# MoE packed token tiles: the SiLU gating, the `sg` staging tiles and the transpose in `Unit.act_gate`, `act_up` and `turn`

A Trainium2 kernel in Tile, reviewed for correctness before it was run.

## The reference

~~~python
import functools
import jax, jax.numpy as jnp
from jax import lax
import numpy as np
D_MODEL = 1024
BATCH = 1
SEQ = 256
DEPTH = 2
HEAD_DIM = 64
N_MOBA_HEADS = 8
N_FOX_HEADS = 8
N_ATTN_HEADS = N_MOBA_HEADS + N_FOX_HEADS
ATTN_WIDTH = N_ATTN_HEADS * HEAD_DIM
ROPE_DIMS = HEAD_DIM // 4
ROPE_THETA = 500000.0
MOBA_BLOCK = 256
MOBA_TOPK = 3
MOBA_QCHUNK = 64
FOX_QBLOCK = 128
FOX_BIAS_MEAN = 2.0
D_RNN = 1280
N_RNN_BLOCKS = 10
RNN_BLOCK_W = D_RNN // N_RNN_BLOCKS
CONV_WIDTH = 4
RG_C = 8.0
D_FF = 2816
N_EXPERTS = 8
TOP_K = 2
D_EXPERT = 3584
MOE_BLOCK = 256
N_EVEN_LAYERS = (DEPTH + 1) // 2
N_ODD_LAYERS = DEPTH // 2
NORM_EPS = 1e-6
kernel_name = "hybrid_moba_fox_rglru_moe"
def rms_norm(x, g):
    xf = x.astype(jnp.float32)
    y = xf * lax.rsqrt(jnp.mean(xf * xf, axis=-1, keepdims=True) + NORM_EPS)
    return (y * g.astype(jnp.float32)).astype(x.dtype)
def apply_partial_rope(x, pos):
    half = ROPE_DIMS // 2
    inv_freq = jnp.power(ROPE_THETA, -jnp.arange(half, dtype=jnp.float32) / half)
    ang = pos.astype(jnp.float32)[:, None] * inv_freq[None, :]
    cos, sin = jnp.cos(ang), jnp.sin(ang)
    x1 = x[..., :half].astype(jnp.float32)
    x2 = x[..., half:ROPE_DIMS].astype(jnp.float32)
    rot = jnp.concatenate([x1 * cos - x2 * sin, x2 * cos + x1 * sin], axis=-1).astype(x.dtype)
    return jnp.concatenate([rot, x[..., ROPE_DIMS:]], axis=-1)
def moba_attention(q, k, v):
    b, h, s, dh = q.shape
    n_blk = -(-s // MOBA_BLOCK)
    s_pad = n_blk * MOBA_BLOCK
    pad = ((0, 0), (0, 0), (0, s_pad - s), (0, 0))
    q, k, v = (jnp.pad(t, pad) for t in (q, k, v))
    k_blocks = k.reshape(b, h, n_blk, MOBA_BLOCK, dh)
    v_blocks = v.reshape(b, h, n_blk, MOBA_BLOCK, dh)
    k_mean = jnp.mean(k_blocks.astype(jnp.float32), axis=3)
    q_block_id = jnp.arange(s_pad) // MOBA_BLOCK
    gate = jnp.einsum('bhsd,bhnd->bhsn', q.astype(jnp.float32), k_mean)
    fully_past = jnp.arange(n_blk)[None, :] < q_block_id[:, None]
    gate = jnp.where(fully_past, gate, -jnp.inf)
    k_sel = min(MOBA_TOPK, n_blk)
    _, sel = lax.top_k(gate, k_sel)
    n_chunks = s_pad // MOBA_QCHUNK
    q_chunks = q.reshape(b, h, n_chunks, MOBA_QCHUNK, dh).transpose(2, 0, 1, 3, 4)
    sel_chunks = sel.reshape(b, h, n_chunks, MOBA_QCHUNK, k_sel).transpose(2, 0, 1, 3, 4)
    scale = HEAD_DIM ** -0.5
    gather = jax.vmap(jax.vmap(lambda blocks, idx: blocks[idx]))
    def one_chunk(args):
        ci, q_c, sel_c = args
        q_start = ci * MOBA_QCHUNK
        blk = q_start // MOBA_BLOCK
        k_own = lax.dynamic_index_in_dim(k_blocks, blk, axis=2, keepdims=False)
        v_own = lax.dynamic_index_in_dim(v_blocks, blk, axis=2, keepdims=False)
        q_pos = q_start + jnp.arange(MOBA_QCHUNK)
        k_pos = blk * MOBA_BLOCK + jnp.arange(MOBA_BLOCK)
        s_own = jnp.einsum('bhqd,bhkd->bhqk', q_c, k_own, preferred_element_type=jnp.float32) * scale
        s_own = jnp.where(k_pos[None, :] <= q_pos[:, None], s_own, -jnp.inf)
        k_g = gather(k_blocks, sel_c)
        v_g = gather(v_blocks, sel_c)
        s_sel = jnp.einsum('bhqd,bhqnkd->bhqnk', q_c, k_g, preferred_element_type=jnp.float32) * scale
        s_sel = jnp.where((sel_c < blk)[..., None], s_sel, -jnp.inf)
        scores = jnp.concatenate([s_own, s_sel.reshape(b, h, MOBA_QCHUNK, k_sel * MOBA_BLOCK)], axis=-1)
        p = jax.nn.softmax(scores, axis=-1).astype(v.dtype)
        p_own = p[..., :MOBA_BLOCK]
        p_sel = p[..., MOBA_BLOCK:].reshape(b, h, MOBA_QCHUNK, k_sel, MOBA_BLOCK)
        return (jnp.einsum('bhqk,bhkd->bhqd', p_own, v_own)
                + jnp.einsum('bhqnk,bhqnkd->bhqd', p_sel, v_g))
    out = lax.map(one_chunk, (jnp.arange(n_chunks), q_chunks, sel_chunks))
    out = out.transpose(1, 2, 0, 3, 4).reshape(b, h, s_pad, dh)
    return out[:, :, :s]
def forgetting_attention(q, k, v, log_f):
    b, h, s, dh = q.shape
    cum = jnp.cumsum(log_f, axis=-1)
    n_qb = s // FOX_QBLOCK
    q_blocks = q.reshape(b, h, n_qb, FOX_QBLOCK, dh).transpose(2, 0, 1, 3, 4)
    cum_blocks = cum.reshape(b, h, n_qb, FOX_QBLOCK).transpose(2, 0, 1, 3)
    k_pos = jnp.arange(s)
    scale = HEAD_DIM ** -0.5
    def one_block(args):
        bi, q_b, cum_q = args
        q_pos = bi * FOX_QBLOCK + jnp.arange(FOX_QBLOCK)
        scores = jnp.einsum('bhqd,bhkd->bhqk', q_b, k, preferred_element_type=jnp.float32) * scale
        scores = scores + cum_q[..., :, None] - cum[:, :, None, :]
        scores = jnp.where(k_pos[None, :] <= q_pos[:, None], scores, -jnp.inf)
        p = jax.nn.softmax(scores, axis=-1).astype(v.dtype)
        return jnp.einsum('bhqk,bhkd->bhqd', p, v)
    out = lax.map(one_block, (jnp.arange(n_qb), q_blocks, cum_blocks))
    return out.transpose(1, 2, 0, 3, 4).reshape(b, h, s, dh)
def hybrid_attention_mixer(h, w_in, b_f, w_out):
    b, s, _ = h.shape
    proj = h @ w_in
    def to_heads(t):
        return t.reshape(b, s, N_ATTN_HEADS, HEAD_DIM).transpose(0, 2, 1, 3)
    q = to_heads(proj[..., :ATTN_WIDTH])
    k = to_heads(proj[..., ATTN_WIDTH:2 * ATTN_WIDTH])
    v = to_heads(proj[..., 2 * ATTN_WIDTH:3 * ATTN_WIDTH])
    f_logit = proj[..., 3 * ATTN_WIDTH:] + b_f
    pos = jnp.arange(s)
    q_m = apply_partial_rope(q[:, :N_MOBA_HEADS], pos)
    k_m = apply_partial_rope(k[:, :N_MOBA_HEADS], pos)
    o_moba = moba_attention(q_m, k_m, v[:, :N_MOBA_HEADS])
    log_f = jax.nn.log_sigmoid(f_logit.astype(jnp.float32)).transpose(0, 2, 1)
    o_fox = forgetting_attention(q[:, N_MOBA_HEADS:], k[:, N_MOBA_HEADS:], v[:, N_MOBA_HEADS:], log_f)
    o = jnp.concatenate([o_moba, o_fox], axis=1).transpose(0, 2, 1, 3).reshape(b, s, ATTN_WIDTH)
    return o @ w_out
def _linear_recurrence_combine(left, right):
    a_l, b_l = left
    a_r, b_r = right
    return a_l * a_r, a_r * b_l + b_r
def rglru_mixer(h, w_in, conv_w, conv_b, w_a, b_a, w_x, b_x, lam, w_out):
    b, s, _ = h.shape
    proj = h @ w_in
    gate_branch, u = proj[..., :D_RNN], proj[..., D_RNN:]
    u_pad = jnp.pad(u, ((0, 0), (CONV_WIDTH - 1, 0), (0, 0)))
    conv = conv_b
    for j in range(CONV_WIDTH):
        conv = conv + u_pad[:, j:j + s] * conv_w[j]
    ub = conv.reshape(b, s, N_RNN_BLOCKS, RNN_BLOCK_W)
    r = jax.nn.sigmoid(jnp.einsum('bsnc,ncd->bsnd', ub, w_a).reshape(b, s, D_RNN) + b_a)
    i = jax.nn.sigmoid(jnp.einsum('bsnc,ncd->bsnd', ub, w_x).reshape(b, s, D_RNN) + b_x)
    log_a = (-RG_C * r.astype(jnp.float32)) * jax.nn.softplus(-lam.astype(jnp.float32))
    a = jnp.exp(log_a)
    mult = jnp.sqrt(-jnp.expm1(2.0 * log_a))
    xin = mult * (i * conv).astype(jnp.float32)
    _, hs = lax.associative_scan(_linear_recurrence_combine, (a, xin), axis=1)
    y = jax.nn.gelu(gate_branch) * hs.astype(h.dtype)
    return y @ w_out
def swiglu(h, w_gate, w_up, w_down):
    return (jax.nn.silu(h @ w_gate) * (h @ w_up)) @ w_down
def moe_swiglu(h, w_router, b_router, w_gate, w_up, w_down):
    b, s, d = h.shape
    n_tok = b * s
    xt = h.reshape(n_tok, d)
    logits = (xt @ w_router).astype(jnp.float32) + b_router.astype(jnp.float32)
    top_logit, top_idx = lax.top_k(logits, TOP_K)
    gates = jax.nn.softmax(top_logit, axis=-1)
    n_asg = n_tok * TOP_K
    exp_flat = top_idx.reshape(-1).astype(jnp.int32)
    tok_flat = jnp.repeat(jnp.arange(n_tok, dtype=jnp.int32), TOP_K)
    gate_flat = gates.reshape(-1)
    order = jnp.argsort(exp_flat)
    exp_sorted = exp_flat[order]
    counts = jnp.zeros((N_EXPERTS,), jnp.int32).at[exp_flat].add(1)
    padded = ((counts + MOE_BLOCK - 1) // MOE_BLOCK) * MOE_BLOCK
    starts = jnp.cumsum(counts) - counts
    pends = jnp.cumsum(padded)
    pstarts = pends - padded
    dest = pstarts[exp_sorted] + (jnp.arange(n_asg, dtype=jnp.int32) - starts[exp_sorted])
    n_blocks = -(-n_asg // MOE_BLOCK) + N_EXPERTS
    cap = n_blocks * MOE_BLOCK
    slot_tok = jnp.zeros((cap,), jnp.int32).at[dest].set(tok_flat[order])
    slot_gate = jnp.zeros((cap,), gates.dtype).at[dest].set(gate_flat[order])
    block_starts = jnp.arange(n_blocks, dtype=jnp.int32) * MOE_BLOCK
    block_exp = jnp.minimum(jnp.searchsorted(pends, block_starts, side='right'), N_EXPERTS - 1)
    def one_block(args):
        tok, e = args
        xb = xt[tok]
        return (jax.nn.silu(xb @ w_gate[e]) * (xb @ w_up[e])) @ w_down[e]
    y_slots = lax.map(one_block, (slot_tok.reshape(n_blocks, MOE_BLOCK), block_exp))
    y_slots = y_slots.reshape(cap, d) * slot_gate[:, None].astype(y_slots.dtype)
    y = jax.ops.segment_sum(y_slots, slot_tok, num_segments=n_tok)
    return y.reshape(b, s, d)
def modulated_sublayer(x, fn, shift, scale, gate, g_pre, g_post):
    h = rms_norm(x, g_pre) * (1.0 + scale[:, None, :]) + shift[:, None, :]
    y = rms_norm(fn(h), g_post)
    return x + gate[:, None, :] * y
def setup_inputs(seed: int = 0) -> dict:
    key = jax.random.key(seed)
    ks = jax.random.split(key, 25)
    f32 = jnp.float32
    ne, no = N_EVEN_LAYERS, N_ODD_LAYERS
    def normal(k, shape, fan_in, gain=1.0):
        return jax.random.normal(k, shape, f32) * (gain * fan_in ** -0.5)
    def small(k, shape, s=0.02):
        return s * jax.random.normal(k, shape, f32)
    x = jax.random.normal(ks[0], (BATCH, SEQ, D_MODEL), f32)
    c = jax.random.normal(ks[1], (BATCH, D_MODEL), f32)
    w_ada = normal(ks[2], (DEPTH, D_MODEL, 6 * D_MODEL), D_MODEL, 0.5)
    b_ada = small(ks[3], (DEPTH, 6 * D_MODEL))
    norm_g = 1.0 + 0.05 * jax.random.normal(ks[4], (DEPTH, 4, D_MODEL), f32)
    attn_w_in = normal(ks[5], (ne, D_MODEL, 3 * ATTN_WIDTH + N_FOX_HEADS), D_MODEL)
    fox_b_f = FOX_BIAS_MEAN + 0.5 * jax.random.normal(ks[6], (ne, N_FOX_HEADS), f32)
    attn_w_out = normal(ks[7], (ne, ATTN_WIDTH, D_MODEL), ATTN_WIDTH)
    ffn_w_gate = normal(ks[8], (ne, D_MODEL, D_FF), D_MODEL)
    ffn_w_up = normal(ks[9], (ne, D_MODEL, D_FF), D_MODEL)
    ffn_w_down = normal(ks[10], (ne, D_FF, D_MODEL), D_FF)
    lru_w_in = normal(ks[11], (no, D_MODEL, 2 * D_RNN), D_MODEL)
    lru_conv_w = normal(ks[12], (no, CONV_WIDTH, D_RNN), CONV_WIDTH)
    lru_conv_b = small(ks[13], (no, D_RNN))
    lru_w_a = normal(ks[14], (no, N_RNN_BLOCKS, RNN_BLOCK_W, RNN_BLOCK_W), RNN_BLOCK_W)
    lru_b_a = small(ks[15], (no, D_RNN))
    lru_w_x = normal(ks[16], (no, N_RNN_BLOCKS, RNN_BLOCK_W, RNN_BLOCK_W), RNN_BLOCK_W)
    lru_b_x = small(ks[17], (no, D_RNN))
    a_pow = jax.random.uniform(ks[18], (no, D_RNN), f32, minval=0.9, maxval=0.999)
    a_base = a_pow ** (1.0 / RG_C)
    lru_lambda = jnp.log(a_base) - jnp.log1p(-a_base)
    lru_w_out = normal(ks[19], (no, D_RNN, D_MODEL), D_RNN)
    moe_w_router = normal(ks[20], (no, D_MODEL, N_EXPERTS), D_MODEL)
    moe_b_router = small(ks[21], (no, N_EXPERTS), 0.01)
    moe_w_gate = normal(ks[22], (no, N_EXPERTS, D_MODEL, D_EXPERT), D_MODEL)
    moe_w_up = normal(ks[23], (no, N_EXPERTS, D_MODEL, D_EXPERT), D_MODEL)
    moe_w_down = normal(ks[24], (no, N_EXPERTS, D_EXPERT, D_MODEL), D_EXPERT)
    return {"x": x, "c": c, "w_ada": w_ada, "b_ada": b_ada, "norm_g": norm_g,
            "attn_w_in": attn_w_in, "fox_b_f": fox_b_f, "attn_w_out": attn_w_out,
            "ffn_w_gate": ffn_w_gate, "ffn_w_up": ffn_w_up, "ffn_w_down": ffn_w_down,
            "lru_w_in": lru_w_in, "lru_conv_w": lru_conv_w, "lru_conv_b": lru_conv_b,
            "lru_w_a": lru_w_a, "lru_b_a": lru_b_a, "lru_w_x": lru_w_x, "lru_b_x": lru_b_x,
            "lru_lambda": lru_lambda, "lru_w_out": lru_w_out,
            "moe_w_router": moe_w_router, "moe_b_router": moe_b_router,
            "moe_w_gate": moe_w_gate, "moe_w_up": moe_w_up, "moe_w_down": moe_w_down}
def reference(x, c, w_ada, b_ada, norm_g, attn_w_in, fox_b_f, attn_w_out,
              ffn_w_gate, ffn_w_up, ffn_w_down, lru_w_in, lru_conv_w, lru_conv_b,
              lru_w_a, lru_b_a, lru_w_x, lru_b_x, lru_lambda, lru_w_out,
              moe_w_router, moe_b_router, moe_w_gate, moe_w_up, moe_w_down):
    cond = jax.nn.silu(c)
    for layer in range(DEPTH):
        i = layer // 2
        mod = cond @ w_ada[layer] + b_ada[layer]
        sh_m, sc_m, g_m, sh_f, sc_f, g_f = jnp.split(mod, 6, axis=-1)
        if layer % 2 == 0:
            mixer = functools.partial(hybrid_attention_mixer, w_in=attn_w_in[i], b_f=fox_b_f[i],
                                      w_out=attn_w_out[i])
            ffn = functools.partial(swiglu, w_gate=ffn_w_gate[i], w_up=ffn_w_up[i], w_down=ffn_w_down[i])
        else:
            mixer = functools.partial(rglru_mixer, w_in=lru_w_in[i], conv_w=lru_conv_w[i],
                                      conv_b=lru_conv_b[i], w_a=lru_w_a[i], b_a=lru_b_a[i],
                                      w_x=lru_w_x[i], b_x=lru_b_x[i], lam=lru_lambda[i],
                                      w_out=lru_w_out[i])
            ffn = functools.partial(moe_swiglu, w_router=moe_w_router[i], b_router=moe_b_router[i],
                                    w_gate=moe_w_gate[i], w_up=moe_w_up[i], w_down=moe_w_down[i])
        x = modulated_sublayer(x, mixer, sh_m, sc_m, g_m, norm_g[layer, 0], norm_g[layer, 1])
        x = modulated_sublayer(x, ffn, sh_f, sc_f, g_f, norm_g[layer, 2], norm_g[layer, 3])
    return x
_drawn_inputs = setup_inputs
def setup_inputs(seed=0):
    import zlib
    import numpy as np
    out = dict(_drawn_inputs(seed))
    spreads = {}
    factors = {'lru_b_a': 36.346, 'lru_b_x': 8.0, 'moe_b_router': 8.0, 'lru_conv_b': 2.928}
    for name, (base, spread) in spreads.items():
        noise = np.random.default_rng([zlib.crc32(name.encode()), seed]).standard_normal(out[name].shape)
        drawn = base * np.exp(spread * noise) if base else spread * noise
        out[name] = __import__('jax').numpy.asarray(drawn.astype(out[name].dtype))
    for name, factor in factors.items():
        out[name] = (out[name] * factor).astype(out[name].dtype)
    return out
~~~

## The kernel before

This version passed the check below.

Parts that the change does not touch are left out, as marked.

~~~python
from contextlib import ExitStack
import concourse.bass as bass
import concourse.tile as tile
from concourse.bass import ds
from concourse import mybir
from concourse._compat import with_exitstack
F32 = mybir.dt.float32
F32R = mybir.dt.float32r
BF16 = mybir.dt.bfloat16
U32 = mybir.dt.uint32
I32 = mybir.dt.int32
AF = mybir.ActivationFunctionType
ALU = mybir.AluOpType
AX = mybir.AxisListType
PSUM = bass.MemoryType.PSUM
P = 128
D = 1024
S = 256
KT = 8
EPS = 1e-6
NEG = -1.0e30
N_RNN = 10
N_EXP = 8
N_CH = 7
SUB = 1024
N_RAW = 6
N_SPLIT = 8
DENSE_AHEAD = 6
WARM = (14, 4, 2)
SM_SPEC = [
# ... lines 31 to 35 left out
SM = {}
# ... lines 37 to 40 left out
SM_COLS = _o
CAPS = [192, 128, 128, 64, 64, 64, 64]
# ... lines 43 to 62 left out
MOE_PHASES = moe_phases()
WIDE_FROM = MOE_PHASES.index((1, 0, 0))
WIDE_LAST = MOE_PHASES.index((1, N_CH - 1, 2))
# ... lines 66 to 108 left out
def trunk_kernel(ctx, tc, xin, cbc, sm_d, at_d, wd, wm, out, stage=9):
    nc = tc.nc
    ctx.enter_context(tc.manual_schedule())
    V, A, T, G, SY = nc.vector, nc.scalar, nc.tensor, nc.gpsimd, nc.sync
    const = ctx.enter_context(tc.tile_pool(name="const", bufs=1))
    raws = ctx.enter_context(tc.tile_pool(name="raws", bufs=N_RAW))
    hl = ctx.enter_context(tc.tile_pool(name="hl", bufs=1))
    tmp = ctx.enter_context(tc.tile_pool(name="tmp", bufs=2))
    ps = ctx.enter_context(tc.tile_pool(name="ps", bufs=1, space=PSUM))
    def bank(tag, bufs=1, dt=F32, shape=(P, 512)):
        return ps.tile(list(shape), dt, name=tag, tag=tag, bufs=bufs)
    def wbank():
        return bank("B", 4)
    x = const.tile([P, 2, D], F32, name="x")
    sm = const.tile([P, SM_COLS], F32, name="sm")
    pd = ExitStack()
    poolD = pd.enter_context(tc.tile_pool(name="poolD", bufs=1))
    cond = poolD.tile([P, D], F32, name="cond")
    modc = const.tile([P, 96], F32, name="modc")
    mhalf = const.tile([P, 2], F32, name="mhalf")
# ... lines 129 to 133 left out
    class Stream:
# ... lines 135 to 143 left out
        def load(s):
            while s.dma_at < len(s.pages):
                if s.live < N_RAW:
                    make = None
                    tiles = [raws.tile([P, 2 * SUB], F32, name="raw")]
                    s.live += 1
                elif s.spare:
                    make = s.spare.pop(0)
                    tiles = make[0]()
                else:
                    return
                src = s.pages[s.dma_at]()
                src = src if len(src.shape) == 2 else src.rearrange("a p c -> p (a c)")
                w = 2 * SUB // len(tiles)
                subs = [t[:, o:o + SUB] for t in tiles for o in range(0, w, SUB)]
                s.dma_at += 1
                if s.dma_at == len(s.pages):
                    tiles, w = subs, SUB
                for i, t in enumerate(tiles):
                    SY.dma_start(t, src[:, i * w:(i + 1) * w])
                s.raw[s.dma_at - 1] = make, subs
# ... lines 165 to 200 left out
        def pair(s, i, dt=F32, names=("raw", "raw")):
            return [hl.tile([P, SUB], dt, name=n, tag=f"{t}{i}") for n, t in zip(names, ("whi", "wlo"))]
# ... lines 203 to 264 left out
    def pre_mod(layer, sc, sh, gi, ab=None, c=slice(0, 8)):
        a, b = ab or [const.tile([P, 8], F32, name=n, bufs=1) for n in ("modA", "modB")]
# ... lines 267 to 274 left out
    def gate_cols(layer, which, gi):
        g = gcol["g"] = tmp.tile([P, 8], F32, name="gcol", bufs=1)
# ... lines 277 to 279 left out
    def gate_steps(pool, tag):
        g = gcol["g"]
        grow = rows["g"] = pool.tile([P, D], F32, name="grow", tag=tag, bufs=1)
        for h in range(2):
            b = wbank()
            for k in range(4):
                T.matmul(b[:, k * P:(k + 1) * P], g[:, h * 4 + k:h * 4 + k + 1].to_broadcast([P, P]),
                         ident, start=True, stop=True)
                yield
            A.activation(grow[:, h * 512:(h + 1) * 512], b, AF.Copy)
    def gate_rows():
        for _ in gate_steps(const, "grow"):
            pass
    def rstd(parts):
        v = tmp.tile([P, 1], F32, name="var", bufs=4)
        V.scalar_tensor_tensor(v, parts[:, 0:1], EPS, parts[:, 1:2], op0=ALU.add, op1=ALU.add)
        r = tmp.tile([P, 1], F32, name="rstd", bufs=4)
        G.tensor_tensor(r, v, mhalf[:, 0:1], op=ALU.pow)
        return r
    def sumsq(src_halves):
        parts = tmp.tile([P, 2], F32, name="parts", bufs=4)
        for h in range(2):
            sq = tmp.tile([P, 512], BF16, name="sq", bufs=1)
            A.activation(sq, src_halves[h], AF.Square, scale=1.0 / 32, accum_out=parts[:, h:h + 1])
        return parts
    def new_xs():
        return const.tile([P, 2, D], F32, name="xs", tag="xs", bufs=1)
# ... lines 307 to 312 left out
    def post_norm(tt, y):
        r = rstd(sumsq(y))
        yg = tmp.tile([P, D], F32, name="yg", bufs=1)
# ... lines 316 to 321 left out
    def transposes(xs, tt, banks):
        for k in range(KT):
            T.transpose(banks[k // 2][:, (k % 2) * 256 + tt * P:(k % 2) * 256 + (tt + 1) * P],
                        xs[:, tt, k * P:(k + 1) * P], ident)
    def split(hi, lo, v32, act=False):
        if act:
            A.activation(hi, v32, AF.Copy)
        else:
            V.tensor_copy(hi, v32)
        V.tensor_tensor(lo, v32, hi.bitcast(F32), op=ALU.subtract)
    def new_hT():
        return [const.tile([P, KT, S], F32R, name=n, tag=n, bufs=1) for n in ("hThi", "hTlo")]
    def make_hT(banks, a, b, pool, hT, ks=range(KT), act=False, bufs=2, keep=None):
        for k in ks:
            v32 = pool.tile([P, S], F32, name="v32", bufs=bufs)
            if keep is not None:
                keep[k] = v32
            A.activation(v32, banks[k // 2][:, (k % 2) * 256:(k % 2) * 256 + 256], AF.Identity,
                         scale=a[:, k:k + 1], bias=b[:, k:k + 1])
            split(hT[0][:, k], hT[1][:, k], v32, act)
        return hT
    def mm3(o, lh, ll, rh, rl, start, stop):
# ... lines 344 to 380 left out
    poolA = pa.enter_context(tc.tile_pool(name="poolA", bufs=1))
    qk, qk32 = {}, {}
    for j in range(8):
        for kind in "qk":
            qk[kind, j] = poolA.tile([P, S], F32, name=f"{kind}{j}")
    v32 = poolA.tile([P, 2, D], F32, name="vall")
    idsel = poolA.tile([P, 8], F32, name="idsel")
    c8 = poolA.tile([P, S], F32, name="c8")
    pb = ExitStack()
    poolH = pb.enter_context(tc.tile_pool(name="poolH", bufs=1))
    at = poolH.tile([P, 640], F32, name="at")
# ... lines 392 to 395 left out
    ws.load()
    A.activation(cond, cond, AF.Silu)
    xs = new_xs()
    banks = [wbank() for _ in range(4)]
# ... lines 400 to 426 left out
    for h in range(2):
        c = slice(h * 512, h * 512 + 512)
        for tt in range(2):
            if h:
                V.tensor_copy(v32[:, tt, c], vb[h][tt])
            else:
                A.activation(v32[:, tt, c], vb[h][tt], AF.Copy)
    ws.fill()
    wf_hi = poolH.tile([P, KT, 72], F32R, name="wf_hi")
    wf_lo = poolH.tile([P, KT, 72], F32R, name="wf_lo")
# ... lines 437 to 442 left out
    def rope(kind, j):
# ... lines 444 to 446 left out
        t2 = poolH.tile([P, S], F32, name="rt2", bufs=2)
# ... lines 448 to 450 left out
    s8 = const.tile([P, N_RNN], F32, name="s8")
    s4 = const.tile([P, N_RNN], F32, name="s4")
    def forget():
# ... lines 454 to 456 left out
        z, za, ones8 = [poolH.tile([72, S], F32, name=n) for n in ("fz", "fza", "ones8")]
        e1, e2, e3, msk = [poolH.tile([P, N_RNN], F32, name=n) for n in ("e1", "e2", "e3", "msk")]
# ... lines 459 to 489 left out
    ADA_QK = [0, 0, 1, 1, 1, 0, 1, 1, 1, 2, 2, 1, 1, 1, 1, 1]
    ADA_SCORE = [2, 0, 1, 1, 2, 2, 3, 1, 3, 1]
    ADA_OUT = [0, 2, 1, 1, 1, 2, 0, 2, 0, 1]
    pend, fox = None, forget()
    for i in range(16):
# ... lines 495 to 498 left out
        if j < 4:
            qk32[kind, j] = poolH.tile([P, S], F32, name="qk32", tag="v32", bufs=4)
            A.activation(qk32[kind, j], b[:, :S], AF.Copy)
        else:
            A.activation(qk[kind, j], b[:, :S], AF.Copy)
        if i > 8:
            next(fox, None)
# ... lines 506 to 511 left out
    poolB = pb.enter_context(tc.tile_pool(name="poolB", bufs=1))
    mask = C("mask")
    pt4 = const.tile([P, 4, 384], F32, name="pt4", tag="hThi", bufs=1)
    def scores(p):
        q, k = qk["q", p], qk["k", p]
        mx = poolB.tile([P, 4], F32, name="mx", bufs=2)
        pr2 = poolB.tile([P, 2, 384], F32, name="pr", bufs=3)
        res = [pr2[:, hh] for hh in range(2)]
        sb = [wbank() for _ in range(2)]
        for tt in range(2):
            n = P + tt * P
            for hh in range(2):
# ... lines 524 to 528 left out
                T.matmul(o, q[r, tt * P:tt * P + P], k[r, :n], start=p < 4, stop=True)
        for hh, (b, pr) in enumerate(zip(sb, res)):
            V.tensor_tensor_reduce(pr[:, :P], b[:, :P], mask[:, P:], 1.0, -3.0e38, op0=ALU.add,
                                   op1=ALU.max, accum_out=mx[:, hh * 2:hh * 2 + 1])
            V.tensor_tensor_reduce(pr[:, P:], b[:, S:], mask, 1.0, -3.0e38, op0=ALU.add, op1=ALU.max,
                                   accum_out=mx[:, hh * 2 + 1:hh * 2 + 2])
        V.tensor_scalar(mx, mx, -0.125, None, op0=ALU.mult)
        return res, mx
    def exps(res, mx):
        sums = poolB.tile([P, 4], F32, name="sums", bufs=2)
        for hh in range(2):
            for tt in range(2):
                c = slice(0, P) if tt == 0 else slice(P, 384)
                j = hh * 2 + tt
                A.activation(res[hh][:, c], res[hh][:, c], AF.Exp, scale=0.125, bias=mx[:, j:j + 1],
                             accum_out=sums[:, j:j + 1])
        return sums
    def norms(sums):
        dg = poolB.tile([P, 4, P], F32, name="dg", bufs=2)
        for j in range(4):
            G.tensor_scalar(dg[:, j], ident, sums[:, j:j + 1], None, op0=ALU.mult)
        return dg
    def turn(p, res, dg):
        for hh in range(2):
            pr = res[hh]
            b = wbank()
            T.matmul(b[:, 0:P], pr[:, P:2 * P], dg[:, 2 * hh + 1], start=True, stop=True)
            T.matmul(b[:, P:2 * P], pr[:, 0:P], dg[:, 2 * hh], start=True, stop=True)
            T.matmul(b[:, 2 * P:3 * P], pr[:, 2 * P:3 * P], dg[:, 2 * hh + 1], start=True, stop=True)
            A.activation(pt4[:, 2 * (p % 2) + hh], b[:, :384], AF.Copy)
    def heads_out(p):
        b = wbank()
        for kt in range(2):
            n = 256 - kt * P
            for hh in range(2):
                c = p * P + hh * 64
                T.matmul(b[hh * 64:hh * 64 + 64, :n], v32[:, kt, c:c + 64],
                         pt4[:, 2 * (p % 2) + hh, kt * 256:kt * 256 + n], start=kt == 0, stop=kt == 1)
        o = poolB.tile([P, S], F32, name="o", bufs=3)
        A.activation(o, b[:, :S], AF.Copy)
        return o
    def out_proj(p, o, w, end):
# ... lines 571 to 573 left out
    Y = y_banks()
# ... lines 575 to 577 left out
    for p in range(10):
# ... lines 579 to 584 left out
        if p < 8:
            res, mx = scores(p)
        if 0 <= p - 2 < 8:
            turn(p - 2, *probs.pop(p - 2))
        if p < 8:
            sums = exps(res, mx)
            ws.fill(0, ADA_SCORE[p])
            V.reciprocal(sums, sums)
            probs[p] = res, norms(sums)
        if 0 <= p - 3:
            out_proj(p - 3, outs.pop(p - 3), ws.next("wo"), False)
# ... lines 596 to 609 left out
    poolH = pa.enter_context(tc.tile_pool(name="poolF", bufs=1))
# ... lines 611 to 613 left out
    Y = y_banks()
    for c in range(6):
# ... lines 616 to 622 left out
        for j in range(n):
            w = ws.next("fu")
            wstat(bs[j][:, S:], w, hi, lo)
            sg = poolH.tile([P, S], F32, name="sg", bufs=2)
            A.activation(sg, bs[j][:, :S], AF.Silu)
            a32 = poolH.tile([P, S], F32, name="a32", bufs=2)
            V.tensor_tensor(a32, sg, bs[j][:, S:], op=ALU.mult)
            ah = poolH.tile([P, S], F32R, name="ah", bufs=5)
            al = poolH.tile([P, S], F32R, name="al", bufs=5)
# ... lines 632 to 659 left out
    def spare(tag, w=2 * SUB, pool=None, bufs=1):
        return (pool or poolM).tile([P, w], F32, name="raw", tag=tag, bufs=bufs)
    pa = ExitStack()
    poolR = pa.enter_context(tc.tile_pool(name="poolR", bufs=1))
    conv = poolR.tile([P, N_RNN, S], F32, name="conv")
    rg, aa = [[poolR.tile([P, 5, S], F32, name=f"{t}{g}", tag=f"{t}{g}") for g in range(2)]
# ... lines 666 to 668 left out
    ge = poolR.tile([P, N_RNN, S], F32, name="ge")
# ... lines 670 to 680 left out
    def conv_split(n):
        ch = poolR.tile([P, S], F32R, name="ch", bufs=2)
        cl = poolR.tile([P, S], F32R, name="cl", bufs=2)
# ... lines 684 to 693 left out
    def gates_act(n, b):
        A.activation(rg[n // 5][:, n % 5], b[:, :S], AF.Sigmoid, bias=C("rb_a")[:, n:n + 1])
        ig = poolR.tile([P, S], F32, name="ig", bufs=2)
# ... lines 697 to 709 left out
    def gated(a, z):
        g = a // 5
        if a % 5 == 0:
            ys[g] = [poolR.tile([P, 5, S], F32R, name="y", tag=f"{t}{g}") for t in ("rg", "aa")]
# ... lines 714 to 732 left out
    for n in range(2 * N_RNN):
# ... lines 734 to 746 left out
        if 2 <= n < N_RNN + 2:
            gb = gates_mm(n - 2)
        if 1 <= n <= N_RNN:
            conv_split(n - 1)
        if n < N_RNN:
            conv_step(n, b)
        if 2 <= n < N_RNN + 2:
            gates_act(n - 2, gb)
        if n < N_RNN:
            ws.done()
# ... lines 757 to 768 left out
    Y = y_banks()
# ... lines 770 to 787 left out
    def router(tt, banks):
        t = slice(tt * P, (tt + 1) * P)
        if not tt:
            rsb["h"] = poolR.tile([P, KT, S], F32, name="h32", tag="ge")
# ... lines 792 to 813 left out
    poolM = pa.enter_context(tc.tile_pool(name="poolM", bufs=1))
    xsp = [poolM.tile([P, 2, D], F32R, name=n, tag=n) for n in ("xhi", "xlo")]
# ... lines 816 to 821 left out
    p1 = poolM.tile([P, 2, 8], F32, name="p1")
    wt = poolM.tile([P, 2, 8], F32, name="wt")
    iota, iota8 = C("iota"), C("iota8")
    lT = poolM.tile([8, S], F32, name="lT", tag="PT", bufs=4)
    A.activation(lT, lb[:8, 256:], AF.Copy)
    for tt in range(2):
        T.matmul(lb[:, tt * 8:tt * 8 + 8], lT[:, tt * P:(tt + 1) * P], ident[:8, :8], start=True, stop=True)
    def tokens_lo(tt):
        V.scalar_tensor_tensor(xsp[1][:, tt], x[:, tt], rx[tt], xsp[0][:, tt].bitcast(F32),
                               op0=ALU.mult, op1=ALU.subtract)
    for tt in range(2):
        A.activation(xsp[0][:, tt], x[:, tt], AF.Copy, scale=rx[tt])
    lg = poolM.tile([P, 2, 8], F32, name="lg")
    m8 = poolM.tile([P, 2, 8], F32, name="m8")
    ix = poolM.tile([P, 2, 8], U32, name="ix")
    ixf = poolM.tile([P, 2, 8], F32, name="ixf")
    g2 = poolM.tile([P, 2, 2], F32, name="g2")
    oh0 = poolM.tile([P, 2, 8], F32, name="oh0")
    sel = poolM.tile([P, 2, 8], BF16, name="sel")
    utri = poolM.tile([P, P], BF16, name="utri")
    one = poolM.tile([P, 1], BF16, name="one")
    V.tensor_copy(utri, C("utri"))
    V.memset(one, 1.0)
    ones = one.to_broadcast([P, P])
    V.tensor_tensor(lg, lb[:, :16].rearrange("p (t e) -> p t e", t=2),
                    C("router_b").unsqueeze(1).to_broadcast([P, 2, 8]), op=ALU.add)
    for tt in range(2):
        V.max(m8[:, tt], lg[:, tt])
    for tt in range(2):
        V.max_index(ix[:, tt], m8[:, tt], lg[:, tt])
    V.tensor_copy(ixf, ix)
    i8 = iota8.unsqueeze(1).to_broadcast([P, 2, 8])
    for t, e in ((oh0, 0), (wt, 1)):
        V.tensor_tensor(t, i8, ixf[:, :, e:e + 1].to_broadcast([P, 2, 8]), op=ALU.is_equal)
    V.tensor_tensor(sel, oh0, wt, op=ALU.add)
    tokens_lo(0)
    warm(bank("y1"), last[-1][0][0], WARM[1])
    rb = wbank()
    T.matmul(rb[:, 0:8], utri, sel[:, 0], start=True, stop=True)
    T.matmul(rb[:, 8:16], ones, sel[:, 0], start=True, stop=False)
    T.matmul(rb[:, 8:16], utri, sel[:, 1], start=False, stop=True)
    T.matmul(rb[:, 16:24], ones, sel[:, 0], start=True, stop=False)
    T.matmul(rb[:, 16:24], ones, sel[:, 1], start=False, stop=True)
    warm(bank("y1"), last[-1][0][0], WARM[2])
    V.scalar_tensor_tensor(p1, rb[:, 0:16].rearrange("p (t e) -> p t e", t=2), 1.0, sel,
                           op0=ALU.add, op1=ALU.mult)
    def column(t, e):
        return lambda tt: t[:, tt, e:e + 1]
    rest = []
    def extra():
        if not rest:
            rest.append(poolM.tile([P, SUB], F32, name="extra", tag="half"))
        return rest[0]
    def gather(items, cols, units, new_bank=lambda: bank("t", 2), taken={}):
        pp = poolM.tile([P, 2, 256], F32R, name="pp", tag="pp", bufs=1)
        o = 0
        offs = []
        for col, n, base in items:
            offs.append(o)
            V.scalar_tensor_tensor(pp[:, :, o:o + n], iota[:, :n].unsqueeze(1).to_broadcast([P, 2, n]),
                                   float(base), col(slice(0, 2)).to_broadcast([P, 2, n]), op0=ALU.add,
                                   op1=ALU.is_equal)
            o += n
        assert o == 256
        res, spans = [], []
        xr = None
        for i in cols:
            n = items[i][1]
            if n == 64:
                if xr is None:
                    w = sum(items[j][1] for j in cols if items[j][1] == 64)
                    if w == 256:
                        xr = const.tile([P, KT, w], F32, name="xTc", tag="hTlo", bufs=1)
                    else:
                        xr = extra()[:, :512].rearrange("p (k s) -> p k s", k=KT)
                    spans.append((offs[i], w, None))
                at = offs[i] - spans[-1][0]
                res.append(xr[:, :, at:at + 64])
                continue
            if i in taken:
                x2 = [t.rearrange("p (k s) -> p k s", k=KT) for t in taken[i]]
            else:
                x2 = [poolM.tile([P, KT, P], F32R, name=m, bufs=2) for m in ("xTh", "xTl")]
            spans.append((offs[i], n, x2))
            res.append(x2)
        for i in range(3):
            yield
        for k in range(KT):
            if k % 2 == 0:
                b = new_bank()
            c = slice(k * P, (k + 1) * P)
            ob = b[:, (k % 2) * 256:(k % 2) * 256 + 256]
            for tt in range(2):
                T.matmul(ob, xsp[0][:, tt, c], pp[:, tt], start=tt == 0, stop=False)
                T.matmul(ob, xsp[1][:, tt, c], pp[:, tt], start=False, stop=tt == 1)
            if k % 2 == 0:
                continue
            kk = slice(k - 1, k + 1)
            v = poolM.tile([P, 2, S], F32, name="vg", tag="v32", bufs=1)
            for o, n, x2 in spans:
                for q in range(2):
                    j = k - 1 + q
                    A.activation(v[:, q, o:o + n] if x2 else xr[:, j], b[:, q * 256 + o:q * 256 + o + n], AF.Identity,
                                 scale=ma[:, j:j + 1], bias=mb[:, j:j + 1])
            for o, n, x2 in spans:
                if x2:
                    split(x2[0][:, kk], x2[1][:, kk], v[:, :, o:o + n], True)
            yield
            yield
        for r, u in zip(res, units):
            u.x.append(r)
    def halves(o, xs, w, n, start, stop):
        for t in range(2):
            T.matmul(o[64 * t:64 * t + 64], xs, w[:, t * n:t * n + n], start=start, stop=stop)
    hc4 = []
    def packed_hT():
        if not hc4:
            t = poolM.tile([P, 4, 256], F32, name="hTc")
            hc4.extend(t[:, i] for i in range(4))
        hc4.append(hc4.pop(0))
        return hc4[0]
    class Unit:
        def __init__(s, rank, weight, kind, base=0):
            s.rank, s.weight, s.kind, s.base = rank, weight, kind, base
            s.wide, s.packed = kind == "A", kind == "C"
            s.packs = [False, True] if s.wide else [s.packed]
            s.tiles = len(s.packs)
            s.pt, s.x, s.sums, s.yc = [], [], None, None
        def maps(s):
            for i in range(s.tiles):
                m = poolM.tile([P, 2, P], F32, name="map", bufs=1)
                for tt in range(2):
                    o, src = m[:, tt], iota
                    if s.packs[i]:
                        o = o.rearrange("p (a b) -> p a b", a=2)
                        src = iota[:, :64].unsqueeze(1).to_broadcast([P, 2, 64])
                    if s.sums:
                        V.tensor_scalar(o, src, s.rank(tt), s.weight(tt), op0=ALU.is_equal, op1=ALU.mult)
                    else:
                        V.tensor_scalar(o, src, float(s.base + i * P), s.rank(tt), op0=ALU.add,
                                        op1=ALU.is_equal)
                for _ in range(4):
                    yield
                b = bank("t", 2)
                for tt in range(2):
                    T.transpose(b[:, tt * P:(tt + 1) * P], m[:, tt], ident)
                pt = poolM.tile([P, S], F32 if s.sums else F32R, name="PT", bufs=4)
                A.activation(pt, b[:, :S], AF.Copy)
                s.pt.append(pt)
                yield
        def proj(s, ws_, banks_, kind, beside):
            def piece(t, w, i):
                for kk in range(2):
                    k = 2 * i + kk
                    c = slice(kk * 512, kk * 512 + 512)
                    if s.packs[t]:
                        o = banks_[t][:, :256] if kind == "g" else banks_[t][:, 256:]
                        halves(o, s.x[t][:, k], w[3][:, c], 256, k == 0, k == KT - 1)
                    else:
                        xh, xl = s.x[t]
                        mm3(banks_[t], xh[:, k], xl[:, k], w[0][:, c], w[1][:, c], k == 0, k == KT - 1)
            ww = [ws_.next(kind) for _ in range(4)] if s.wide else [None] * 4
            if s.wide:
                for i in range(4):
                    piece(1, ww[i], i)
            for i in range(4):
                piece(0, ww[i] or ws_.next(kind), i)
                beside(i)
                ws_.done()
        def act_gate(s, gb):
            if s.packs[0]:
                return [None]
            g = poolM.tile([P, 512], F32, name="sg", bufs=2)
            A.activation(g, gb[0], AF.Silu)
            return [g, None][:s.tiles]
        def act_up(s, g, ub):
            for t in range(s.tiles):
                if s.packs[t]:
                    g[t] = poolM.tile([P, 512], F32, name="sg", bufs=2)
                    A.activation(g[t], ub[t], AF.Copy)
                else:
                    V.tensor_tensor(g[t], g[t], ub[t], op=ALU.mult)
            return g
        def turn(s, a):
            res = []
            for t in range(s.tiles):
                if t:
                    yield None
                b = bank("t", 2)
                for j in range(4):
                    T.transpose(b[:, j * P:(j + 1) * P], a[t][:, j * P:(j + 1) * P], ident)
                if s.packs[t]:
                    v = poolM.tile([P, 2, S], F32, name="v32", bufs=1)[:, 0]
                    A.activation(v, b[:, :256], AF.Silu)
                    hc = packed_hT()
                    V.tensor_tensor(hc, v, b[:, 256:], op=ALU.mult)
                    res.append(hc)
                else:
                    hh = poolM.tile([P, 512], F32R, name="hTh", bufs=2)
                    hlo = poolM.tile([P, 512], F32R, name="hTl", bufs=2)
                    A.activation(hh, b, AF.Copy)
                    V.tensor_tensor(hlo, b, hh.bitcast(F32), op=ALU.subtract)
                    res.append((hh, hlo))
            yield res
        def down(s, ws_, hT, c, beside, end):
            def piece(yb, w, t, j, first, last):
                if s.packs[t]:
                    m = (0, 2, 1, 3)[j]
                    halves(yb[0], hT[t][:, m * 64:m * 64 + 64], w[3], 512, first, last)
                    return
                for h in range(2):
                    q = slice(h * 512, h * 512 + 512)
                    hh, hlo = hT[t]
                    sl = slice(j * P, (j + 1) * P)
                    mm3(yb[h], hh[:, sl], hlo[:, sl], w[0][:, q], w[1][:, q], first, last)
            if s.yc:
                b = wbank()
                for j in range(4):
                    piece([b], ws_.next("d"), 0, j, j == 0, j == 3)
                    if j == 3:
                        if c == 0:
                            V.tensor_copy(s.yc[0], b)
                        else:
                            V.tensor_tensor(s.yc[0], s.yc[0], b, op=ALU.add)
                        end()
                    beside(j)
                    ws_.done()
                return
            if not s.wide:
                if c == 0:
                    s.yb = [bank("y0")] if s.packed else [bank("y0"), bank("y1")]
                for j in range(4):
                    w = ws_.next("d")
                    piece(s.yb, w, 0, j, c == 0 and j == 0, c == N_CH - 1 and j == 3)
                    if j == 3:
                        end()
                    beside(j)
                    ws_.done()
                return
            if c == 0:
                s.ya = [poolM.tile([P, D], F32, name="ya", tag="xhi"), extra()[:, 512:]]
            ww = [ws_.next("d") for _ in range(4)]
            for t in (1, 0):
                yb = [bank("y1")] if t else [wbank(), wbank()]
                for j in range(4):
                    piece(yb, ww[j], t, j, j == 0, j == 3)
                    if not t and j < 3:
                        beside(j)
                        ws_.done()
                for h, b in enumerate(yb):
                    o = s.ya[t][:, h * 512:h * 512 + 512]
                    if c == 0:
                        V.tensor_copy(o, b)
                    else:
                        V.tensor_tensor(o, o, b, op=ALU.add)
            end()
            beside(3)
            ws_.done()
    class Moe:
        def __init__(s, stream, first):
            s.ws, s.first, s.late, s.tasks = stream, first, [], []
            s.gate, s.up, s.turns, s.hT = {}, {}, [], {}
        def tick(s):
            for q in (s.late, s.tasks):
                while q:
                    try:
                        next(q[0])
                        return
                    except StopIteration:
                        q.pop(0)
        def drain(s, q):
            while q:
                for _ in q.pop(0):
                    pass
        def phase(s, u, c, w, ph_last=False, alone=False):
            free = alone or not u.packed
            def beside(i):
                if i == 0 and w == 1:
                    s.gate[u] = u.act_gate(s.gate[u])
                for t in s.turns[:]:
                    if (i == 3 and (free or not t[0].packed)) or (ph_last and i):
                        while t in s.turns:
                            s.turn(t)
                if free:
                    s.tick()
                if i == 3 and w == 1:
                    s.turns.append([u, c, u.turn(u.act_up(s.gate.pop(u), ub))])
            if w == 2 and (u, c) not in s.hT:
                s.finish_turn(u, c)
            if w == 0:
                if c == 0 and len(u.x) < u.tiles:
                    s.drain(s.tasks)
                s.gate[u] = s.up[u] = [wbank() for _ in range(u.tiles)]
                u.proj(s.ws, s.gate[u], "g", beside)
            elif w == 1:
                ub = [b if p else wbank() for b, p in zip(s.up.pop(u), u.packs)]
                u.proj(s.ws, ub, "u", beside)
            else:
                s.down(u, c, s.hT.pop((u, c)), beside)
        def turn(s, t):
            h = next(t[2])
            if h:
                s.hT[t[0], t[1]] = h
                s.turns.remove(t)
        def finish_turn(s, u, c):
            for t in s.turns[:]:
                while t in s.turns and t[:2] == [u, c]:
                    s.turn(t)
        def down(s, u, c, hT, beside):
            if c == 0 and not u.wide and not u.yc:
                s.drain(s.late)
            def end():
                if c == N_CH - 1:
                    if len(u.pt) < u.tiles:
                        s.drain(s.tasks)
                    s.drain(s.late)
                    s.late.append(s.scatter(u))
                    s.tick()
            u.down(s.ws, hT, c, beside, end)
        def scatter(s, u):
            if u.sums:
                y = tmp.tile([P, D], F32, name="ysb", tag="yg", bufs=1)
                A.activation(y[:, :512], u.yb[0], AF.Copy)
                for _ in range(3):
                    yield
                for tt in range(2):
                    for h in range(2):
                        r = slice(64 * h, 64 * h + 64)
                        T.matmul(u.sums[tt][h], u.pt[0][r, tt * P:(tt + 1) * P], y[r, :512], start=False, stop=True)
                        yield h == 1
                return
            if u.wide:
                ys = [[u.ya[0][:, :512], u.ya[0][:, 512:]], [u.ya[1]]]
            else:
                ys = [u.yc or u.yb]
            if s.first:
                total["acc"] = const.tile([P, 2, D], F32, name="acc", tag="xs", bufs=1)
            acc, first = total["acc"], s.first
            s.first = False
            for t, parts in enumerate(ys):
                for i, src in enumerate(parts):
                    yr = tmp.tile([P, 2, 512], F32R, name="yr", tag="yg", bufs=1)
                    split(yr[:, 0], yr[:, 1], src, True)
                    yield
                    yield
                    whole = len(parts) == 2
                    for h in (i,) if whole else range(2):
                        q = slice(h * 512, h * 512 + 512)
                        r = slice(None) if whole else slice(64 * h, 64 * h + 64)
                        for tt in range(2):
                            b = bank("t", 2)
                            for j in range(2):
                                T.matmul(b, u.pt[t][r, tt * P:(tt + 1) * P], yr[r, j], start=j == 0, stop=j == 1)
                            if first:
                                V.tensor_scalar(acc[:, tt, q], b, u.weight(tt), None, op0=ALU.mult)
                            else:
                                V.scalar_tensor_tensor(acc[:, tt, q], b, u.weight(tt), acc[:, tt, q],
                                                       op0=ALU.mult, op1=ALU.add)
                            yield
        def finish(s, close):
            s.drain(s.tasks)
# ... lines 1183 to 1193 left out
    cnts = poolM.tile([P, 8], F32, name="cnts")
    srt = poolM.tile([P, 8], F32, name="srt")
    perm = poolM.tile([P, 8], U32, name="perm")
    permf = poolM.tile([P, 8], F32, name="permf")
    permi = poolM.tile([P, 8], I32, name="permi")
    V.tensor_copy(cnts, rb[:, 16:24])
    over = poolM.tile([P, 1], F32, name="over")
    overi = poolM.tile([P, 1], I32, name="overi")
    ohr = poolM.tile([P, 7, 8], F32, name="ohr")
    pr = poolM.tile([P, 2, 7], F32, name="pr")
    wtr = poolM.tile([P, 2, 7], F32, name="wtr")
    jk = poolM.tile([P, 8], F32, name="jk")
    def ranks():
# ... lines 1207 to 1232 left out
        prod = poolM.tile([P, 512], F32, name="sg", bufs=2)[:, :112]
# ... lines 1234 to 1250 left out
    units[4].yc = [poolM.tile([P, 512], F32, name="yc")]
# ... lines 1252 to 1288 left out
    res = const.tile([P, 2, D], F32, name="res", tag="hTlo")
    def closing(y):
        rs = []
        for tt in range(2):
            parts = sumsq(y[tt])
            for h, q in enumerate(cols):
                V.tensor_tensor(res[:, tt, q], y[tt][h], rows["g"][:, q], op=ALU.mult)
            rs.append(rstd(parts))
            yield
        for tt in range(2):
            for q in cols:
                V.scalar_tensor_tensor(res[:, tt, q], res[:, tt, q], rs[tt], x[:, tt, q], op0=ALU.mult, op1=ALU.add)
                SY.dma_start(out[tt * P:(tt + 1) * P, q], res[:, tt, q])
    acc = total["acc"]
    moe.finish(closing(units[7].sums))
    for tt in range(2):
        for h, q in enumerate(cols):
            A.activation(acc[:, tt, q], units[7].sums[tt][h], AF.Copy)
    with tc.If(flag > 0):
        capv = poolM.tile([P, 8], F32, name="capv")
        ctr = poolM.tile([P, 1], F32, name="ctr")
        tt8 = poolM.tile([P, 8], F32, name="tt8")
# ... lines 1311 to 1317 left out
        ro = poolM.tile([P, 2, 2], F32, name="ro")
        zero = poolM.tile([P, 2, 1], F32, name="zero")
        V.memset(zero, 0.0)
        xsp[:] = [poolM.tile([P, 2, D], F32R, name=n, tag=n) for n in ("xhi", "xlo")]
        for tt in range(2):
            r = rstd(sumsq([x[:, tt, :512], x[:, tt, 512:]]))
            for h in range(2):
                q = slice(h * 512, (h + 1) * 512)
                z = poolM.tile([P, 512], F32, name="sg", bufs=2)
# ... lines 1327 to 1402 left out
def layout(i):
# ... lines 1404 to 1440 left out
    for hh in range(2):
        for d in range(half):
            for o, sg in ((0, -1.0), (half, 1.0)):
                r = hh * 64 + o + d
                at[r, 0:256] = cos[:, d]
                at[r, 256:512] = sin[:, d]
                src = hh * 64 + (half - o) + d
                at[src, 512 + r] = sg
    mg = i["moe_w_gate"][0].reshape(8, 4, 2, P, N_CH, 512)
    mu = i["moe_w_up"][0].reshape(8, 4, 2, P, N_CH, 512)
# ... lines 1451 to 1462 left out
_INS = ["x", "c", "sm", "at", "wd", "wm"]
def kernel(**inputs):
# ... lines 1465 to 1470 left out
    for name in _INS:
        a = laid[name]
        arrays[f"in_{name}_dram"] = a
        args.append(nc.dram_tensor(f"in_{name}_dram", a.shape, mybir.dt.from_np(a.dtype),
                                   kind="ExternalInput").ap())
    args.append(nc.dram_tensor("out_0_dram", (S, D), F32, kind="ExternalOutput").ap())
# ... lines 1477 to 1481 left out
~~~

## The change

The 64-token packed tiles now apply SiLU to the gate half of their shared PSUM bank in `act_gate`, as full tiles already do, and multiply by the up half in `act_up`. The gated product is formed before the transpose, so a packed tile needs two PE transposes instead of four. One ScalarE copy then moves the result into the `hTc` slot. Full and packed tiles follow the same path, and the `v32` scratch leaves `turn`.

~~~diff
--- before.py
+++ after.py
@@ -988,34 +988,29 @@
                 piece(0, ww[i] or ws_.next(kind), i)
                 beside(i)
                 ws_.done()
         def act_gate(s, gb):
-            if s.packs[0]:
-                return [None]
-            g = poolM.tile([P, 512], F32, name="sg", bufs=2)
-            A.activation(g, gb[0], AF.Silu)
-            return [g, None][:s.tiles]
+            res = []
+            for t in range(s.tiles):
+                n = 256 if s.packs[t] else 512
+                res.append(poolM.tile([P, n], F32, name=f"sg{n}", tag="sg", bufs=2))
+                A.activation(res[t], gb[t][:, :n], AF.Silu)
+            return res
         def act_up(s, g, ub):
             for t in range(s.tiles):
-                if s.packs[t]:
-                    g[t] = poolM.tile([P, 512], F32, name="sg", bufs=2)
-                    A.activation(g[t], ub[t], AF.Copy)
-                else:
-                    V.tensor_tensor(g[t], g[t], ub[t], op=ALU.mult)
+                V.tensor_tensor(g[t], g[t], ub[t][:, 256:] if s.packs[t] else ub[t], op=ALU.mult)
             return g
         def turn(s, a):
             res = []
             for t in range(s.tiles):
                 if t:
                     yield None
                 b = bank("t", 2)
-                for j in range(4):
+                for j in range(2 if s.packs[t] else 4):
                     T.transpose(b[:, j * P:(j + 1) * P], a[t][:, j * P:(j + 1) * P], ident)
                 if s.packs[t]:
-                    v = poolM.tile([P, 2, S], F32, name="v32", bufs=1)[:, 0]
-                    A.activation(v, b[:, :256], AF.Silu)
                     hc = packed_hT()
-                    V.tensor_tensor(hc, v, b[:, 256:], op=ALU.mult)
+                    A.activation(hc, b[:, :256], AF.Copy)
                     res.append(hc)
                 else:
                     hh = poolM.tile([P, 512], F32R, name="hTh", bufs=2)
                     hlo = poolM.tile([P, 512], F32R, name="hTl", bufs=2)
~~~

## The check

The check is the build for the chip, then a run in the instruction-level simulator with its race detector on. The run must end, and the outputs must be finite and agree with the reference within bounds. The ways it can end:

A. it passes
B. a data race: two accesses to the same memory (SBUF, PSUM or DRAM) that nothing orders, a PSUM bank conflict among them
C. a semaphore race: a wait that different increments can meet, or an increment or clear that is not ordered with a wait and can change what the wait sees
D. deadlock or hang: instructions wait on each other for ever, whether the build finds the cycle, the simulator stops, or the run times out
E. NaN or inf turns up in an output or on the way
F. wrong values: finite, but they differ from the reference by more than the check allows
G. a read of memory that was never written or still holds another tile's data, or an access out of bounds
H. the build refuses the kernel: no space, an operand or instruction that the hardware rules do not allow, or a check of the builder such as low-precision accumulation
I. the chip stops the program with an error

## The review, before the run

**Arithmetic and layout.** The old code transposed gate blocks j=0,1 and up blocks j=2,3, then computed `silu(b[:, :256]) * b[:, 256:]`. The new code multiplies first and transposes blocks 0 and 1 into `b[:, :256]`. SiLU and the product are elementwise, so `hc` has the same [128, 256] layout. The order `m = (0, 2, 1, 3)[j]` in `down` still fits. `V.tensor_tensor(g[t], g[t], ub[t][:, 256:] ...)` has equal shapes and one PSUM input. Safe.

**Bank aliasing.** `s.gate[u] = s.up[u] = [...]` is one list, and `ub` keeps the same bank for a packed tile. `act_gate` reads `gb[t][:, :256]` and `act_up` reads `[:, 256:]`. The list survives until `act_gate` replaces `s.gate[u]`. Safe.

**PSUM order in a packed unit.** `beside(0)` runs after up piece 0, so ScalarE reads columns 0:256 while the up group in columns 256:512 of that bank is still open.
- The PSUM page of the Trainium skill says a `first_mm` clears bits over the whole bank but leaves the data. The old whole-bank copy also read the gate half after the up group's start, and that version passed.
- PE and ScalarE on one bank need ordering. Both accesses are to one tile, and Tile orders same-bank pairs within a tensor. Up piece 1 therefore waits for the SiLU, which costs time but gives no collision.
- In the wide unit all four `piece(1, ww[i], i)` calls precede `beside(0)`, so its tail bank is quiet.

**Slots of `sg` (bufs=2).** This place deserves the least trust. A packed tile formerly took its slot in `act_up` at i == 3, after the loop over `s.turns`. It now takes it at i == 0, before that loop.
- A 128-row unit pending (1) plus a packed unit (1) makes 2, which fits. The reverse order also makes 2.
- A wide unit alone takes 2 at i == 0. Its previous pair is transposed at i == 3 of the phase after the up phase, so any gate or down phase between two up phases frees both.
- A wide up phase followed directly by a packed up phase would need 2 + 1 = 3. The packed SiLU would wait for transposes issued at i == 3, while up pieces 1 to 3 wait for that SiLU to leave their bank. That is a cycle.
- A packed up phase directly before a wide one also needs 1 + 2 = 3. The wide up pieces write another bank, so a cycle there would need other PE work behind the stalled ScalarE queue.

Both bad cases need two adjacent up phases, one of them wide, and `moe_phases` is not shown. `units[4].yc` and the `free` test show that packed phases are mixed with others. The four slots of `hTc` suggest that down trails up by a chunk. A gate or down phase between the two up phases would flush the pending turn. This suspicion stays open.

**Other slots.** `t` banks are used as before, one per tile. `hTc` is one rotated tile with tracked accesses, now written by ScalarE instead of VectorE. Dropping `v32` from `turn` removes a claim on a bufs=1 tag that `gather` also uses.

**Space and rules.** `sg256` and `sg512` share tag `sg`, whose slot takes the larger size, so SBUF does not grow. Tags with unequal shapes already exist (`pt4` on `hThi`, `lT` on `PT`). `act_gate` fills all 256 columns, and only blocks 0 and 1 are transposed, so nothing unwritten is read. All operands are F32, and ScalarE and VectorE may read PSUM.

**Numerics.** SiLU now acts on the PSUM gate directly rather than on a transposed copy. The fp32 product is then transposed. No precision is lost that the old path kept.

Chances: A 61%, B 4%, C 1%, D 26%, E 1%, F 3%, G 2%, H 2%, I 0%.

Forecast: A

## The result

The version deadlocked.

~~~text
DeadlockException: Deadlock detected!
Tile sg256_8984 (needed by I-8985, InstActivation from kernel.py::996) is waiting for a slot of tag 'sg' of pool 'poolM' (bufs=2); all of that tag's slots are held by sg256_8907, sg512_8982.
Tile t_9030 (needed by I-9031, InstMatmult from kernel.py::1009) is waiting for a slot of tag 't' (without tag= or offset=, a tile's tag is its name) of pool 'ps' (bufs=2); all of that tag's slots are held by t_9000, t_9016.
Tile raw_9055 (needed by I-9057, InstDMACopy from kernel.py::163) is waiting for a slot of tag 'whi2' of pool 'hl' (bufs=1); all of that tag's slots are held by raw_8866.
If the tiles on a line above must be live at the same time, raise bufs= for their tag or give some of them another tag.
  line 1472, in kernel: with tile.TileContext(nc) as tc:
~~~

## The repair

A later version passed the same check. Against the failing version:

~~~diff
--- before.py
+++ after.py
@@ -983,27 +983,32 @@
             ww = [ws_.next(kind) for _ in range(4)] if s.wide else [None] * 4
             if s.wide:
                 for i in range(4):
                     piece(1, ww[i], i)
             for i in range(4):
                 piece(0, ww[i] or ws_.next(kind), i)
                 beside(i)
                 ws_.done()
         def act_gate(s, gb):
-            res = []
-            for t in range(s.tiles):
-                n = 256 if s.packs[t] else 512
-                res.append(poolM.tile([P, n], F32, name=f"sg{n}", tag="sg", bufs=2))
-                A.activation(res[t], gb[t][:, :n], AF.Silu)
-            return res
+            if s.packs[0]:
+                return [None]
+            g = poolM.tile([P, 512], F32, name="sg", bufs=2)
+            A.activation(g, gb[0], AF.Silu)
+            return [g, None][:s.tiles]
         def act_up(s, g, ub):
             for t in range(s.tiles):
-                V.tensor_tensor(g[t], g[t], ub[t][:, 256:] if s.packs[t] else ub[t], op=ALU.mult)
+                if s.packs[t]:
+                    b = ub[t]
+                    g[t] = poolM.tile([P, 512], F32, name="sg", bufs=2)[:, :256]
+                    A.activation(g[t], b[:, :256], AF.Silu)
+                    V.tensor_tensor(g[t], g[t], b[:, 256:], op=ALU.mult)
+                else:
+                    V.tensor_tensor(g[t], g[t], ub[t], op=ALU.mult)
             return g
         def turn(s, a):
             res = []
             for t in range(s.tiles):
                 if t:
                     yield None
                 b = bank("t", 2)
                 for j in range(2 if s.packs[t] else 4):
                     T.transpose(b[:, j * P:(j + 1) * P], a[t][:, j * P:(j + 1) * P], ident)
~~~

## Why

**The fault.** The changed `act_gate` allocates and writes one `sg` tile for every tile of the unit:

`res.append(poolM.tile([P, n], F32, name=f"sg{n}", tag="sg", bufs=2))`

It runs from `beside` at `i == 0` of an up phase. The old code took the packed tile's `sg` in `act_up`, at `i == 3`, after the loop over `s.turns`.

**Code order.**
1. `sg256_8907` has the lowest number of the three `sg` tiles. The name `sg256` is made only in `act_gate`, so an earlier up phase wrote it.
2. `sg512_8982` and then `sg256_8984` follow. A 512 tile directly before a 256 tile is the loop of a wide unit, `s.packs = [False, True]`: trip t=0, then t=1. I-8985, reported at line 996, is the SiLU of trip t=1.
3. `t_9000` and `t_9016` come next.
4. I-9031 follows them. Line 1009 is the transpose in `turn`, and it needs `t_9030`.

**Who waits.** The pending tile plus the wide pair makes 1 + 2 = 3 claims on two slots. I-8985 waits for `sg256_8907`, which its transposes release. A turn pending from an earlier phase is issued later in the same up phase, at `i == 3` (or from `i == 1` if `ph_last`), so I-9031 fits as its transpose.

I-9031 waits in turn for a `t` slot. The holders lie after I-8985 in code order. `gather` and `maps` empty their `t` banks with `A.activation`, which after I-8985 would queue behind it; `scatter` empties its banks on VectorE. The message shows that the two holders are not released, which closes the cycle, but not by which of these paths. The `raw_9055` line looks like a consequence.

**Why a packed unit's tile fits `sg256_8907`.** A packed turn may outlive several phases. With `free = alone or not u.packed`, the test `(free or not t[0].packed)` is false for it in a packed phase that is not `alone`, so such a phase leaves it pending unless `ph_last` is set or the phase is the unit's own down phase for the same chunk `c`, which calls `finish_turn`. A wide unit's own earlier pair would have been transposed by `i == 3` of its next gate phase.

**The repair.** It restores `act_gate` word for word, so a wide unit takes one `sg` at `i == 0`: 1 pending + 1 = 2. The packed tile is allocated in `act_up` again, and its SiLU moves there, beside its product. In a wide up phase the turns loop has already issued the pending transposes when `act_up` runs at `i == 3`, so the count is 1 + 1 = 2.

This cures the cycle rather than hiding it, since `bufs=2` is unchanged and the third early claim is gone. The two-transpose form and the single copy into `hc` stay, so they were not the cause. The `[:, :256]` slice of a 512-wide tile and the local `b` matter only for shape and reading.

**Not settled.** `moe_phases` is left out, so the exact phase sequence is unknown. The owners of `t_9000` and `t_9016` are not identified. If they belong to `scatter`, which can take a bank on successive ticks where `gather` and `maps` yield in between, VectorE empties them, and its dependence on the stalled ScalarE queue would run through `split` or left-out stream code. That ScalarE keeps code order under `manual_schedule` is inferred from the message.

## On a chip

The build stops, so no program reaches a chip. If the same order of waits were emitted it would be expected to hang: the Trainium skill's "Debugging Trainium Hangs" names unsatisfiable waits as a cause, and its PSUM page gives ScalarE a strict FIFO queue (not run).

## The review in hindsight

The review picked the right resource and the right sum. It wrote "A packed up phase directly before a wide one also needs 1 + 2 = 3", then discounted it: "The wide up pieces write another bank, so a cycle there would need other PE work behind the stalled ScalarE queue." That PE work was not looked for.

Most of it was in printed code. `beside` calls `s.tick()` whenever a wide phase calls it, and the tasks advanced there take `t` banks: `gather` and `maps` empty theirs on ScalarE, `scatter` on VectorE. The turn that would free `sg` needs a bank of the same tag. The line "`t` banks are used as before, one per tile" counted tiles and did not ask who empties them.

A second step was wrong: "A gate or down phase between the two up phases would flush the pending turn." For a packed turn, `(free or not t[0].packed)` is false in a packed phase that is not `alone`, so without `ph_last` another packed unit's phase leaves it pending. The window for three claims can therefore be wider than two adjacent up phases, and that could be read off without `moe_phases`.

The review left the suspicion open, put 26% on D and still forecast A.

## What to carry to other kernels

When a change moves a tile's first write earlier, recount the live tiles of its tag at the new point, including those whose release is issued later in the same phase. If the count exceeds `bufs`, follow the releasing instruction through every other slot it needs, and ask which engine empties those slots and whether that engine is the one now waiting or depends on it. Read the conditions that defer a release before assuming that the next phase performs it.
